# A change to a kernel

A Trainium2 kernel in raw Bass. Each change is traced through the code before it is run; then its result is given, and at the end why.

## The inputs

From the reference program:

~~~python
D_MODEL = 1024
BATCH = 1
SEQ = 1024
DEPTH = 2
GRID_W = 64
CTX_LEN = 256
Q_BLOCK = 128
ROPE_BASE = 10000.0
RMS_EPS = 1e-6
LN_EPS = 1e-5
MLA_HEADS = 8
MLA_Q_LORA = 384
MLA_KV_LORA = 256
MLA_NOPE = 64
MLA_ROPE = 32
MLA_V = 64
MLA_QK = MLA_NOPE + MLA_ROPE
MLA_SCALE = MLA_QK ** -0.5
HEAD_DIM = 64
GQA_HEADS = 8
GQA_KV_HEADS = 2
GQA_GROUP = GQA_HEADS // GQA_KV_HEADS
GQA_SCALE = HEAD_DIM ** -0.5
MIX_WIDTH = MLA_HEADS * MLA_V + GQA_HEADS * HEAD_DIM
IN_SPLITS = (MLA_Q_LORA,
             MLA_Q_LORA + MLA_KV_LORA,
             MLA_Q_LORA + MLA_KV_LORA + MLA_ROPE,
             MLA_Q_LORA + MLA_KV_LORA + MLA_ROPE + GQA_HEADS * HEAD_DIM,
             MLA_Q_LORA + MLA_KV_LORA + MLA_ROPE + (GQA_HEADS + GQA_KV_HEADS) * HEAD_DIM)
IN_COLS = MLA_Q_LORA + MLA_KV_LORA + MLA_ROPE + (GQA_HEADS + 2 * GQA_KV_HEADS) * HEAD_DIM
N_GROUPS = 4
EXPERTS_PER_GROUP = 8
N_EXPERTS = N_GROUPS * EXPERTS_PER_GROUP
TOP_K = 2
D_FF_EXPERT = 512
MOE_BLOCK = 128
def setup_inputs(seed: int = 0) -> dict:
    key = jax.random.key(seed)
    ks = jax.random.split(key, 26)
    f32 = jnp.float32
    L, D = DEPTH, D_MODEL
    def nrm(k, shape, scale):
        return jax.random.normal(k, shape, f32) * scale
    return {
        "x": nrm(ks[0], (BATCH, SEQ, D), 1.0),
        "c": nrm(ks[1], (BATCH, D), 1.0),
        "ctx": nrm(ks[2], (BATCH, CTX_LEN, D), 1.0),
        "c_ctx": nrm(ks[3], (D,), 1.0),
        "w_ada": nrm(ks[4], (L, D, 6 * D), D ** -0.5),
        "b_ada": nrm(ks[5], (L, 6 * D), 0.02),
        "w_in": nrm(ks[6], (L, D, IN_COLS), D ** -0.5),
        "g_q_a": 1.0 + nrm(ks[7], (L, MLA_Q_LORA), 0.02),
        "w_q_b": nrm(ks[8], (L, MLA_Q_LORA, MLA_HEADS * MLA_QK), MLA_Q_LORA ** -0.5),
        "g_kv_a": 1.0 + nrm(ks[9], (L, MLA_KV_LORA), 0.02),
        "w_kv_b": nrm(ks[10], (L, MLA_KV_LORA, MLA_HEADS * (MLA_NOPE + MLA_V)), MLA_KV_LORA ** -0.5),
        "g_gqa_q": 1.0 + nrm(ks[11], (L, HEAD_DIM), 0.02),
        "g_gqa_k": 1.0 + nrm(ks[12], (L, HEAD_DIM), 0.02),
        "w_o": nrm(ks[13], (L, MIX_WIDTH, D), MIX_WIDTH ** -0.5 * BETA),
        "ln1_g": 1.0 + nrm(ks[14], (L, D), 0.02),
        "ln1_b": nrm(ks[15], (L, D), 0.02),
        "w_router_grp": nrm(ks[16], (L, D, N_GROUPS), D ** -0.5),
        "b_router_grp": nrm(ks[17], (L, N_GROUPS), 0.01),
        "w_router_exp": nrm(ks[18], (L, D, N_EXPERTS), D ** -0.5),
        "b_router_exp": nrm(ks[19], (L, N_EXPERTS), 0.01),
        "w_gate": nrm(ks[20], (L, N_EXPERTS, D, D_FF_EXPERT), D ** -0.5),
        "w_up": nrm(ks[21], (L, N_EXPERTS, D, D_FF_EXPERT), D ** -0.5),
        "w_down": nrm(ks[22], (L, N_EXPERTS, D_FF_EXPERT, D), D_FF_EXPERT ** -0.5 * BETA),
        "ln2_g": 1.0 + nrm(ks[23], (L, D), 0.02),
        "ln2_b": nrm(ks[24], (L, D), 0.02),
    }
def setup_inputs(seed=0):
    import zlib
    import numpy as np
    out = dict(_drawn_inputs(seed))
    spreads = {}
    factors = {'ctx': 4.284,
     'g_q_a': 8.0,
     'g_kv_a': 8.0,
     'g_gqa_q': 8.0,
     'g_gqa_k': 8.0,
     'b_router_grp': 8.0,
     'b_router_exp': 6.266}
    for name, (base, spread) in spreads.items():
        noise = np.random.default_rng([zlib.crc32(name.encode()), seed]).standard_normal(out[name].shape)
        drawn = base * np.exp(spread * noise) if base else spread * noise
        out[name] = __import__('jax').numpy.asarray(drawn.astype(out[name].dtype))
    for name, factor in factors.items():
        out[name] = (out[name] * factor).astype(out[name].dtype)
    return out
~~~

## The kernel

This version passes the check below. Parts that the changes do not touch are left out, as marked.

~~~python
import numpy as np
import concourse.bass as bass
from concourse import mybir
from contextlib import ExitStack, contextmanager
F32 = mybir.dt.float32
I32 = mybir.dt.int32
F32R = mybir.dt.float32r
ALU = mybir.AluOpType
ACT = mybir.ActivationFunctionType
AX = mybir.AxisListType
P = 128
D = 1024
SEQ = 1024
CTX = 256
DEPTH = 2
KC = D // P
CT = CTX // P
LT = SEQ // P
NT = CT + LT
# ... lines 20 to 26 left out
H_GQA, H_KV, HD = 8, 2, 64
# ... lines 28 to 34 left out
NGRP, PER, NE, TOPK, FF = 4, 8, 32, 2, 512
# ... lines 36 to 39 left out
AD_N, AD_Q, AD_K, AD_BUF = 1024, 256, 2, 4
# ... lines 41 to 46 left out
        self.eng, self.sem, self.base, self.n = eng, sem, 0, 0
# ... lines 48 to 66 left out
def projections(nc, A, S, C, R, layer):
# ... lines 68 to 70 left out
    with ExitStack() as cx:
# ... lines 72 to 74 left out
        def sem(name, start=1):
            return new_semaphore(f"{name}{layer}", start)
# ... lines 77 to 121 left out
        else:
# ... lines 123 to 134 left out
            gate_loaded, late_gate = sem("gate_loaded", 0), sem("late_gate", 0)
# ... lines 136 to 138 left out
        w_loaded, x_loaded, z_loaded = sem("w_loaded"), sem("x_loaded"), [sem(f"z_loaded{n}", 0) for n in range(3)]
# ... lines 140 to 158 left out
        def _(sp):
# ... lines 160 to 200 left out
            else:
                sp.wait_ge(old_x, 16)
                sp.wait_ge(gate_loaded, 16)
# ... lines 204 to 206 left out
            sp.dma_start(w_q[:, :, :], A["w_q_b"][layer].rearrange("(a p) n -> p a n", p=P)).then_inc(w_loaded, 16)
            sp.dma_start(w_kv[:, :, :], A["w_kv_b"][layer].rearrange("(a p) n -> p a n", p=P)).then_inc(w_loaded, 16)
# ... lines 209 to 213 left out
            if first_layer:
                sp.wait_ge(ad_out, AD_STEPS + 1)
                ada = S["ada"].rearrange("s (i j n) -> s i j n", j=4, n=AD_Q)
                for j in range(4):
                    sp.dma_start(ada[:, :, j, :], ad_row[32 * j:32 * j + 2, :, :]).then_inc(ad_stored, 16)
# ... lines 219 to 222 left out
        def _(pool):
# ... lines 224 to 232 left out
            if first_layer:
# ... lines 234 to 239 left out
                for j in range(4):
                    pool.dma_start(ad_row[32 * j:32 * j + 2, :, :], bias[j].partition_broadcast(2)).then_inc(ad_bias, 16)
# ... lines 242 to 244 left out
            with nc.allow_non_contiguous_dma(reason="a few thousand column entries"):
                if not first_layer:
                    for s in range(2):
                        for n, part in enumerate((0, 1)):
                            o = layer * 6 * D + part * D
                            pool.dma_start(mod[:, s, n, :], S["ada"][s, o:o + D].rearrange("(a p) -> p a", p=P)).then_inc(prep, 16)
                pool.dma_start(g_col[:, 0:3], A["g_q_a"][layer].rearrange("(a p) -> p a", p=P)).then_inc(prep, 16)
                pool.dma_start(g_col[:, 3:5], A["g_kv_a"][layer].rearrange("(a p) -> p a", p=P)).then_inc(prep, 16)
            pool.dma_start(r_a[:, 0, :], A["g_gqa_q"][layer].partition_broadcast(P)).then_inc(prep, 16)
            pool.dma_start(r_a[:, 1, :], A["g_gqa_k"][layer].partition_broadcast(P)).then_inc(prep, 16)
# ... lines 255 to 289 left out
        def _(act):
# ... lines 291 to 298 left out
            def load_x(t):
# ... lines 300 to 304 left out
                act.dma_start(xt[:, :], src.rearrange("(t p) n -> t p n", p=P)[bass.ds(at, 1)]
                              .rearrange("a p n -> p (a n)")).then_inc(x_loaded, 16)
# ... lines 307 to 368 left out
            if first_layer:
                with nc.allow_non_contiguous_dma(reason="two vectors in columns"):
                    act.dma_start(ad_c[:, 0, :], A["c_ctx"].rearrange("(p a) -> p a", a=KC)).then_inc(ad_small, 16)
                    act.dma_start(ad_c[:, 1, :], A["c"][0].rearrange("(p a) -> p a", a=KC)).then_inc(ad_small, 16)
            if first_layer:
                load_x(0)
            else:
                load_old(0)
                o = (layer - 1) * 6 * D + 5 * D
                act.dma_start(cbc[:, 0, :], S["ada"][0, o:o + D].partition_broadcast(P)).then_inc(gate_loaded, 16)
                act.dma_start(cbc[:, 2, :], A["ln2_g"][layer - 1].partition_broadcast(P)).then_inc(rows_loaded, 16)
                act.dma_start(cbc[:, 3, :], A["ln2_b"][layer - 1].partition_broadcast(P)).then_inc(rows_loaded, 16)
                act.dma_start(cbc[:, 1, :], S["ada"][1, o:o + D].partition_broadcast(P)).then_inc(late_gate, 16)
# ... lines 382 to 392 left out
            nc.scalar.activation(modt[:, CT:NT], mod[:, 1:2].to_broadcast([P, LT, 2, KC]), ACT.Copy).then_inc(modt_ready, 1)
# ... lines 394 to 438 left out
        def _(dve):
            ch = Chain(dve, dve_step)
            def turn(dst, src, heads, half, table, tile):
# ... lines 442 to 446 left out
                for part in range(2):
                    for h in range(2):
                        o, i = part * 2 * half + h * half, part * 2 * half + (1 - h) * half
                        last = ch.step(nc.vector.tensor_tensor(b[:, :, o:o + half], src[:, :, i:i + half],
                                                               sin[:, :, o:o + half], ALU.mult))
                dve.wait_ge(dve_step, last + 1)
# ... lines 453 to 511 left out
            def part_b2(t, g):
                dve.wait_ge(q_stored, 16 * NST * t + 1)
                for n, dst in enumerate((kT, kT, qT, qT)):
                    h0 = 4 * (n % 2)
                    dve.wait_ge(hi_done, 4 * t + n + 2)
                    nc.vector.tensor_tensor(dst[1][:, h0:h0 + 4, :], tp[n % 2][0:QK, :, :],
                                            dst[0][:, h0:h0 + 4, :].bitcast(F32), ALU.subtract).then_inc(freed[n % 2], 1)
# ... lines 519 to 526 left out
            def gated(t):
                dve.wait_ge(y_used, t + 2)
                gate = 0 if isinstance(t, int) and t < CT else 1
                nc.vector.tensor_tensor(cu[:, :], cu[:, :], cbc[:, gate, :], ALU.mult).then_inc(c_step, 1)
# ... lines 531 to 540 left out
            def center(t):
                dve.wait_ge(mv_ready, t + 2)
                dve.wait_ge(x_ready, t + 1)
                nc.vector.scalar_tensor_tensor(cn[:, :], cu[:, :], cmv[:, 0:1], cbc[:, 2, :], ALU.subtract, ALU.mult).then_inc(c_centered, 1)
# ... lines 545 to 567 left out
            if not first_layer:
                dve.wait_ge(gate_loaded, 16)
# ... lines 570 to 596 left out
            def fold():
                dve.wait_ge(w_loaded, 33)
                dve.wait_ge(t_loaded, 33)
                for k in range(3):
                    ch.step(nc.vector.tensor_scalar(w_q[:, k, :], w_q[:, k, :], g_col[:, k:k + 1], None, ALU.mult))
                for k in range(2):
                    ch.step(nc.vector.tensor_scalar(w_kv[:, k, :], w_kv[:, k, :], g_col[:, 3 + k:4 + k], None, ALU.mult))
            def tile(t, ahead, nxt, first=False, last=False):
# ... lines 605 to 607 left out
                part_a2(t - 1, t + 2 if ahead else None)
                assert ch.n == A2
                if first:
                    fold()
                    ch.start(PRE)
                    ch.n = A2
                part_b1(t - 1, g, t + 2 if ahead else None, t + 1 if nxt else None)
# ... lines 615 to 618 left out
                if last:
# ... lines 620 to 631 left out
            tile(NT - 1, False, False, last=True)
# ... lines 633 to 636 left out
        def _(pe):
# ... lines 638 to 640 left out
            def part_x(t, taken):
                if first_layer:
                    pe.wait_ge(x_loaded, 16 * (t + 1) + 1)
# ... lines 644 to 650 left out
            def groups(jobs, taken, between=None):
                for n, job in enumerate(jobs):
                    b = n % 2
                    bank_free(b, taken + n // 2)
                    for k, (src, rows) in enumerate(job):
                        ins = nc.tensor.transpose(tp[b][0:rows, k, :], src, ident[:, :])
# ... lines 657 to 732 left out
            def tile(t, first=False, last=False):
# ... lines 734 to 754 left out
                if last:
# ... lines 756 to 762 left out
            tile(NT - 1, last=True)
# ... lines 764 to 767 left out
def attention(nc, S, C, layer):
    G0 = H_MLA // 2
    first_layer = layer < DEPTH - 1
    U = []
    for pair in range(HEADS // 2):
        if first_layer:
            U.append((pair, 0, CT, CT))
        for half in range(2):
            U.append((pair, CT + half * LT // 2, LT // 2, NT))
    LATENT = [u for u in range(len(U)) if U[u][3] == NT]
# ... lines 778 to 780 left out
    def place(u):
        return U[u] + (U[u][2] * P,)
    def ahead(u, k):
        if U[u][3] != NT:
# ... lines 785 to 793 stand in the diff
            return []
        n = LATENT.index(u)
        if k == 6 and n + 1 < len(LATENT):
            return ([u + 1] if U[u + 1][3] == CT else []) + [LATENT[n + 1]]
        return []
    early = [0, 1] if first_layer else [0]
    begun = [(v, s) for v in early for s in range(2 * U[v][2])] + [(LATENT[1], s) for s in range(2)]
    T_BEFORE = {(v, s): early.index(v) for v in early for s in range(2 * U[v][2])}
    T_BEFORE.update({(LATENT[1], s): len(early) for s in range(2)})
    turns = list(early)
# ... lines 804 to 811 stand in the diff
    def rows_set(u):
        return 16 * sum(2 * U[w][2] for w in range(u % QR, u + 1, QR))
    def inverted(u, k):
        if U[u][3] != NT or u == 0:
# ... lines 816 to 823 left out
    PRO = A_NO[LATENT[1], 1] + 1
    with ExitStack() as cx:
# ... lines 826 to 828 left out
        def sem(n):
            return new_semaphore(f"at_{n}{layer}", 0)
# ... lines 831 to 848 left out
        k_loaded, g_loaded, v_loaded = [[sem(f"k_loaded{s}{x}") for x in range(2)] for s in range(2)], [sem(f"g_loaded{x}") for x in range(2)], sem("v_loaded")
# ... lines 850 to 860 left out
        def load_q(eng, u, x):
# ... lines 862 to 866 left out
            else:
                h = 2 * (pair - G0)
                rows = P if x == 0 else HD
                src = S["q_gqa"][t0:t0 + na, 0:rows, h:h + 2, :]
                dst = q[0:rows, s, x, 0:na]
# ... lines 872 to 923 left out
        def _(pe):
            def begin(v, s):
                pair, t0, na, kb, nq = place(v)
                a, h, n = s // 2, s % 2, A_NO[v, s]
                if s == 0:
                    pe.wait_ge(q_loaded[v % QR][0], 16 * (v // QR + 1))
                    if pair < G0:
                        pe.wait_ge(k_loaded[pair % 2][0], 16 * (pair // 2 + 1))
                    else:
                        pe.wait_ge(g_loaded[0], 16)
                if n >= PRO:
                    pe.wait_ge(max_done, n)
                elif n >= 2:
                    pe.wait_ge(max_done, n - 1)
                bank = score_bank(n)
                if T_BEFORE[v, s]:
                    pe.wait_ge(nm_out, T_BEFORE[v, s])
                if pair < G0:
                    qq, kk = q[0:QK, v % QR, 0, a, h, :], km[0:QK, pair % 2, 0, h, :]
                else:
                    qq, kk = q[:, v % QR, 0, a, h, :], kg[:, (pair - G0) // 2, :]
                for lo, hi in SC:
                    if lo < kb * P:
                        hi = min(hi, kb * P)
                        ins = nc.tensor.matmul(bank[:, lo:hi], qq, kk[:, lo:hi], start=True, stop=True)
                ins.then_inc(a_full, 1)
# ... lines 950 to 955 left out
            def scores(u, k):
# ... lines 957 to 970 left out
                for h in range(2):
# ... lines 972 to 978 left out
                    for m, (kk, qq) in enumerate(passes):
                        ins = nc.tensor.matmul(st[:, j % 2, h, 0:nq], kk, qq, start=(m == 0), stop=(m == len(passes) - 1))
                ins.then_inc(s_full, 1)
            def values(u, k):
                pair, t0, na, kb, nq = place(u)
                j = AT[u] + k
                if j == 0:
                    pe.wait_ge(v_loaded, 16)
# ... lines 987 to 1001 left out
            for v in early:
                for s in range(2 * U[v][2]):
                    begin(v, s)
                turn(v)
            for s in range(2):
                begin(LATENT[1], s)
            pe.wait_ge(ones_set, 3)
            for u in range(len(U)):
                for k in range(U[u][3]):
# ... lines 1011 to 1013 left out
                    for v, s in ahead(u, k):
                        begin(v, s)
                    if k == 0 and u > 0:
                        for i in range(U[u - 1][3] - 2, U[u - 1][3]):
                            values(u - 1, i)
                    if k == 1 and u > 0:
# ... lines 1020 to 1025 stand in the diff
            sums(u)
        @block.scalar
        def _(act):
            def exponential(u, k):
# ... lines 1030 to 1047 left out
            def take_row(v):
                na, n = U[v][2], T_NO[v]
                act.wait_ge(nm_full, n + 1)
                if n >= 2:
                    w = turns[n - 2]
# ... lines 1053 to 1073 left out
        def _(dve):
            def maximum(v, s):
                kb = U[v][3]
                dve.wait_ge(a_full, A_NO[v, s] + 1)
                nc.vector.tensor_reduce(nm[:, v % 3, s:s + 1], score_bank(A_NO[v, s])[:, 0:kb * P], AX.X, ALU.max, negate=True).then_inc(max_done, 1)
# ... lines 1079 to 1095 left out
            for v, s in begun[:PRO]:
                maximum(v, s)
            for u in range(len(U)):
                for k in range(U[u][3]):
                    for v, s in ahead(u, k):
# ... lines 1101 to 1106 stand in the diff
            nq = U[u][2] * P
            dve.wait_ge(r_full, u + 1)
            dve.wait_ge(ot_ready, u - 1)
            nc.vector.reciprocal(rinv[:, u % 2, 0:nq], op[:, 0:nq]).then_inc(inv_done, 1)
# ... lines 1111 to 1117 left out
        def _(pool):
            pool.wait_ge(k_loaded[0][1], 16)
            pool.wait_ge(q_loaded[2][1], 16)
            pool.dma_start(va[:, :, :], S["v_s"].rearrange("(t p) n -> p t n", p=P)).then_inc(v_loaded, 16)
            pool.dma_start(kg[:, :, :].bitcast(F32), S["k_gqa"][:, 0:H_KV, :]).then_inc(g_loaded[0], 16)
            pool.dma_start(kl[0:HD, :, :].bitcast(F32), S["k_gqa"][0:HD, H_KV:2 * H_KV, :]).then_inc(g_loaded[1], 16)
            for u in range(len(U) - 1):
# ... lines 1125 to 1136 left out
                for h in range(2):
                    pool.dma_start(rinv[VD * h:VD * h + VD, s, 0:nq], S["inv_s"][s, h * nq:(h + 1) * nq].partition_broadcast(VD)).then_inc(r_spread, 16)
# ... lines 1139 to 1143 left out
def norm_steps(nc, dve, ch, u, stats, mv, rs_wait, gain, bias, out, filler):
# ... lines 1145 to 1148 left out
    rstd = rs_wait(nc.vector.bn_aggr(mv[:, :], stats[:, :, :]))
    ch.link(nc.vector.tensor_scalar(u[:, :], u[:, :], mv[:, 0:1], rstd, ALU.subtract, ALU.mult))
    ch.link(nc.vector.tensor_tensor(u[:, :], u[:, :], gain, ALU.mult))
    return nc.vector.tensor_tensor(out, u[:, :], bias, ALU.add)
def pool_rstd(nc, pool, C, mv, veps, rstd, mv_ready, eps_done, rstd_ready, t):
    pool.wait_ge(mv_ready, t + 2)
    nc.gpsimd.tensor_tensor(veps[:, :], mv[:, 1:2], C["eps"][:, 15:16], ALU.add).then_inc(eps_done, 1)
    pool.wait_ge(eps_done, t + 2)
    nc.gpsimd.tensor_tensor(rstd[:, :], veps[:, :], C["mhalf"][:, 0:1], ALU.pow).then_inc(rstd_ready, 1)
def mix_and_route(nc, A, S, C, T, LG, layer):
    first = 0 if layer < DEPTH - 1 else CT
    n_tiles = NT - first
    n_ctx = CT - first
    streams = (0, 1) if n_ctx else (1,)
    NR = NGRP + NE
    WP = 4
    PK = KC // WP
    name = f"{layer}"
    with ExitStack() as cx:
# ... lines 1168 to 1170 left out
        def sem(n):
            return new_semaphore(f"mr_{n}_{name}", 0)
# ... lines 1173 to 1175 left out
        w_r = sb("w_r", [P, KC, NR])
        b_r = sb("b_r", [P, NR])
        bc = sb("bc", [P, 2, 3, D])
        ln = sb("ln", [P, 2, D])
# ... lines 1180 to 1190 left out
        mv = sb("mv", [P, 2])
        veps = sb("veps", [P, 1])
        rstd = sb("rstd", [P, 1])
        filler = sb("filler", [P, 1])
        tp = [cx.enter_context(nc.psum_tensor(f"mr_tp{b}_{name}", [P, 4, P], F32)) for b in range(2)]
        mps = [cx.enter_context(nc.psum_tensor(f"mr_mp{b}_{name}", [P, D], F32)) for b in range(2)]
# ... lines 1197 to 1209 stand in the diff
        @block.sync
        def _(sp):
            def load(t):
                sp.dma_start(ot[:, t % 2], S["o_s"][t + first]).then_inc(o_loaded[t % 2], 16)
            load(0)
            for p in range(WP):
                part = slice(p * PK, (p + 1) * PK)
                sp.dma_start(w_o[:, part, :], A["w_o"][layer].rearrange("(a p) n -> p a n", p=P)[:, part, :]).then_inc(w_loaded[p], 16)
            load(1)
            for k, tile in T["tiles"].items():
                sp.dma_start(tile[(slice(None),) * len(tile.shape)], C["dram"][k]).then_inc(T["loaded"], 16)
            for t in range(2, n_tiles):
                sp.wait_ge(ol_done, t - 1)
# ... lines 1223 to 1241 stand in the diff
                pool.wait_ge(eps_done, t + 1)
                nc.gpsimd.tensor_tensor(rstd[:, :], veps[:, :], C["mhalf"][:, 0:1], ALU.pow).then_inc(rstd_done, 1)
        @block.scalar
        def _(act):
# ... lines 1246 to 1257 left out
            def load_x(t):
                if layer == 0:
                    src = A["ctx"][0].rearrange("(t p) n -> t p n", p=P)[t] if t < n_ctx else A["x"][0].rearrange("(t p) n -> t p n", p=P)[t - n_ctx]
                else:
                    src = row(S["x_s"], t)
                act.dma_start(xt[:, :], src).then_inc(x_loaded, 16)
            load_x(0)
            take_o(0)
            for p in range(WP):
                part = slice(p * PK, (p + 1) * PK)
                act.wait_ge(w_loaded[p], 16)
                nc.scalar.activation(wh[:, part, :], w_o[:, part, :], ACT.Copy).then_inc(wh_done, 1)
            take_o(1)
            for t in range(n_tiles):
                if t > 0:
                    take_h(t - 1)
                if t + 2 < n_tiles:
                    take_o(t + 2)
                if t + 1 < n_tiles:
# ... lines 1277 to 1280 left out
                act.wait_ge(x1_ready, t + 1)
                act.dma_start(row(S["x_s"], t), x1[:, :]).then_inc(x1_stored, 16)
            take_h(n_tiles - 1)
            act.wait_ge(x1_stored, 16 * n_tiles)
            act.wait_ge(h_stored, 16 * n_tiles)
        @block.tensor
        def _(pe):
# ... lines 1288 to 1292 left out
            def half(t, n):
# ... lines 1294 to 1304 left out
            def route(t):
# ... lines 1306 to 1308 left out
                for k in range(KC):
                    ins = nc.tensor.matmul(rp[:, 0:NR], hT[:, k, :], w_r[:, k, :], start=(k == 0), stop=(k == KC - 1))
# ... lines 1311 to 1319 left out
            for t in range(1, n_tiles):
                if t >= 2:
                    turn(t - 2)
                pe.wait_ge(ol_done, t + 1)
# ... lines 1324 to 1332 stand in the diff
                turn(t)
                route(t)
        @block.vector
        def _(dve):
            def rest_o(t):
                dve.wait_ge(oh_done, t + 1)
                nc.vector.tensor_tensor(ol[:, t % 2], ot[:, t % 2], oh[:, t % 2].bitcast(F32), ALU.subtract).then_inc(ol_done, 1)
            def logits(t):
                dve.wait_ge(r_full, t + 1)
                nc.vector.tensor_tensor(LG[:, t + first, :], rp[:, 0:NR], b_r[:, :], ALU.add).then_inc(r_taken, 1)
            def norm(t):
                stream = 0 if t < n_ctx else 1
                for n in range(2):
                    dve.wait_ge(mix_full, 2 * t + n + 1)
                    nc.vector.tensor_tensor(u[:, n * 512:(n + 1) * 512], mps[t % 2][:, n * 512:(n + 1) * 512],
                                            bc[:, stream, 0, n * 512:(n + 1) * 512], ALU.mult).then_inc(gated, 1)
                dve.wait_ge(gated, 2 * t + 2)
                dve.wait_ge(x_loaded, 16 * (t + 1))
# ... lines 1351 to 1353 left out
                    nc.vector.bn_stats(stats[:, n, :], u[:, n * 512:(n + 1) * 512]).then_inc(stats_done, 1)
                dve.wait_ge(stats_done, 2 * t + 2)
                nc.vector.memset(filler[:, :], 0.0)
                nc.vector.bn_aggr(mv[:, :], stats[:, :, :]).then_inc(mv_ready, 1)
# ... lines 1358 to 1366 stand in the diff
                    dve.wait_ge(t_full, 2 * t)
# ... lines 1368 to 1373 stand in the diff
            def fold(n, s):
                nc.vector.scalar_tensor_tensor(z[:, :], bc[:, s, 2, :], 1.0, ln[:, 1, :], ALU.add, ALU.mult).then_inc(folded, 1)
                dve.wait_ge(folded, 3 * n + 1)
                nc.vector.tensor_tensor(bc[:, s, 1, :], bc[:, s, 1, :], z[:, :], ALU.add).then_inc(folded, 1)
                nc.vector.scalar_tensor_tensor(bc[:, s, 2, :], bc[:, s, 2, :], 1.0, ln[:, 0, :], ALU.add, ALU.mult).then_inc(folded, 1)
                dve.wait_ge(folded, 3 * n + 3)
            rest_o(0)
            for p in range(WP):
                dve.wait_ge(wh_done, p + 1)
# ... lines 1383 to 1393 stand in the diff
            logits(n_tiles - 1)
def routing(nc, S, C, tables, R, layer):
    t0 = 0 if layer < DEPTH - 1 else CT
    nt = NT - t0
    nb = n_blocks(nt)
    MAXB = nt
    with ExitStack() as cx:
# ... lines 1401 to 1403 left out
        def sem(n, start=1):
            return new_semaphore(f"rt_{n}{layer}", start)
# ... lines 1406 to 1414 left out
        ex = sb("ex", [P, nt, NGRP])
        ohg = sb("ohg", [P, nt, NGRP])
        oh = [sb(f"oh{k}", [P, nt, PER]) for k in range(TOPK)]
        sel = sb("sel", [P, nt, NGRP, PER])
        leg = sb("leg", [P, nt, PER])
        E = [sb(f"E{k}", [P, nt, NGRP, PER]) for k in range(TOPK)]
        cnt = sb("cnt", [P, nt, NE])
        before = sb("before", [P, nt + 1, NE])
# ... lines 1423 to 1442 left out
        slots_ready, ids_done, begun = sem("slots_ready"), sem("ids_done"), sem("begun", 0)
# ... lines 1444 to 1446 left out
        def _(sp):
            sp.sem_inc(begun, 1)
# ... lines 1449 to 1466 left out
        def _(dve):
# ... lines 1468 to 1477 left out
            lg = LG[:, :, 0:NGRP]
            le = LG[:, :, NGRP:NGRP + NE].rearrange("p t (g x) -> p t g x", g=NGRP)
            dve.wait_ge(tables["loaded"], 16 * len(T) * (layer + 1))
            dve.wait_ge(begun, 1)
            ch.link(V.tensor_reduce(m[:, :], lg, AX.X, ALU.max))
            V.tensor_tensor(ex[:, :, :], lg, wide(m[:, :], NGRP), ALU.subtract).then_inc(shifted, 1)
            first_equal(ohg[:, :, :], lg, m[:, :], T["rev"][:, PER - NGRP:PER], NGRP)
            ch.link(V.tensor_tensor(sel[:, :, :, :], le, ohg[:, :, :].unsqueeze(3).to_broadcast([P, nt, NGRP, PER]), ALU.mult))
# ... lines 1486 to 1490 left out
            V.tensor_tensor(e2[:, :], m2[:, :], m1[:, :], ALU.subtract).then_inc(shifted, 1)
            first_equal(oh[1][:, :, :], leg[:, :, :], m2[:, :], T["rev"][:, :], PER)
            for k in range(TOPK):
                ch.link(V.tensor_tensor(E[k][:, :, :, :], ohg[:, :, :].unsqueeze(3).to_broadcast([P, nt, NGRP, PER]),
                                        oh[k][:, :, :].unsqueeze(2).to_broadcast([P, nt, NGRP, PER]), ALU.mult))
# ... lines 1496 to 1528 left out
            ch.link(V.tensor_tensor(dest[:, :, :], dest[:, :, :], off[:, :, :], ALU.subtract))
# ... lines 1530 to 1533 left out
            ch.link(V.scalar_tensor_tensor(first[:, :], T["odd"][:, 0:nj], steps_half[:, 0:1], T["half"][:, 0:nj], ALU.mult, ALU.add))
# ... lines 1535 to 1559 left out
def experts(nc, A, S, C, R, layer):
    nb = n_blocks(NT if layer < DEPTH - 1 else LT)
    turns = (nb + 1) // 2
    FC = FF // P
    PK = 4
    LO0 = 5
    PIECES, USES = 6, 5
    with ExitStack() as cx:
# ... lines 1568 to 1570 left out
        def sem(n, start=1):
            return new_semaphore(f"ex_{n}{layer}", start)
# ... lines 1573 to 1575 left out
        xb = sb("xb", [P, 2, D])
# ... lines 1577 to 1589 left out
        raw_full = [[sem(f"raw_full{u}{p}", 0) for p in range(PIECES)] for u in range(2)]
        x_loaded = [sem(f"x_loaded{u}", 0) for u in range(2)]
        hi_done, lo_done, piece_used = sem("hi_done"), sem("lo_done", LO0), sem("piece_used")
        x_turned, xh_done, xl_done = sem("x_turned"), sem("xh_done"), sem("xl_done")
# ... lines 1594 to 1600 stand in the diff
        @block.gpsimd
        def _(pool):
            def rows_in(u, b):
                pool.indirect_dma_start(xb[:, u, :], None, S["h_s"][:, :], bass.IndirectOffsetOnAxis(R["src"][:, b:b + 1], 0),
                                        bounds_check=NT * P - 1, oob_is_err=False).then_inc(x_loaded[u], 16)
            def piece(u, b, p):
                w = A["w_gate" if p < 2 else "w_up" if p < 4 else "w_down"]
                w = w.rearrange("l e (r a) n -> (l e r) (a n)", r=2 * P)
                pool.indirect_dma_start(wr[:, u, p].rearrange("p a n -> p (a n)"), None, w,
# ... lines 1610 to 1618 stand in the diff
            for b in range(nb):
                u = b % 2
                with pool.If(b < n):
# ... lines 1622 to 1630 left out
        def _(sp):
            n = filled(sp)
            for b in range(nb):
                u = b % 2
                with sp.If(b < n):
                    for p in range(PIECES):
                        sp.wait_ge(raw_full[u][p], 16 * (b // 2 + 2))
                    sp.wait_ge(x_loaded[u], 16 * (b // 2 + 2))
# ... lines 1639 to 1641 left out
        def _(pe):
            def turn_x(u, loads, k):
                if k == 0:
                    pe.wait_ge(x_loaded[u], 16 * loads)
                for c in range(4):
                    ins = nc.tensor.transpose(tx[k][:, c, :], xb[:, u, bass.ts(4 * k + c, P)], C["ident"][:, :])
# ... lines 1648 to 1688 left out
            with pe.Fori(0, turns) as i:
# ... lines 1690 to 1704 left out
        def _(act):
# ... lines 1706 to 1725 left out
            with act.Fori(0, turns) as i:
# ... lines 1727 to 1749 left out
        def _(dve):
            def rest_x(b, k):
                dve.wait_ge(xh_done, 2 * b + k + 2)
                nc.vector.tensor_tensor(xl[:, 4 * k:4 * k + 4, :], tx[k][:, :, :], xh[:, 4 * k:4 * k + 4, :].bitcast(F32),
                                        ALU.subtract).then_inc(xl_done, 1)
            def rest_h(b, k):
                dve.wait_ge(hh_done, 2 * b + k + 2)
                nc.vector.tensor_tensor(hl[:, 2 * k:2 * k + 2, :], th[k][:, 0:2, :], hh[:, 2 * k:2 * k + 2, :].bitcast(F32),
                                        ALU.subtract).then_inc(hl_done, 1)
            def low(b, u, p):
# ... lines 1760 to 1765 stand in the diff
            for p in range(4):
                low(0, 0, p)
            with dve.Fori(0, turns) as i:
# ... lines 1769 to 1786 left out
def combine(nc, A, S, C, R, layer, out):
    t0 = CT
    nt = NT - t0
    with ExitStack() as cx:
# ... lines 1791 to 1793 left out
        def sem(n):
            return new_semaphore(f"cb_{n}{layer}", 0)
        y = sb("y", [P, nt, TOPK, D])
        x = sb("x", [P, nt, D])
        bc = sb("bc", [P, 3, D])
# ... lines 1799 to 1804 left out
        mv = sb("mv", [P, 2, 2])
# ... lines 1806 to 1808 left out
        y_loaded, x_loaded = [sem(f"y_loaded{t}") for t in range(nt)], [sem(f"x_loaded{t}") for t in range(nt)]
        gate_loaded, norm_loaded, out_stored = sem("gate_loaded"), sem("norm_loaded"), [sem(f"out_stored{b}") for b in range(2)]
        weights_spread, summed, gated, added, stats_done = sem("weights_spread"), sem("summed"), sem("gated"), sem("added"), sem("stats_done")
        mv_ready, eps_done, rstd_done = sem("mv_ready"), sem("eps_done"), sem("rstd_done")
        centered, x2_ready = sem("centered"), sem("x2_ready")
        block = cx.enter_context(nc.Block())
        @block.gpsimd
        def _(pool):
            def spread(t):
                pool.wait_ge(mv_ready, t + 1)
                nc.gpsimd.tensor_tensor(veps[:, :], mv[:, t % 2, 1:2], C["eps"][:, 15:16], ALU.add).then_inc(eps_done, 1)
# ... lines 1820 to 1834 left out
        def _(act):
            c0 = layer * 6 * D + 5 * D
            xs = S["x_s"].rearrange("(t p) n -> t p n", p=P)
            act.dma_start(x[:, 0, :], xs[t0]).then_inc(x_loaded[0], 16)
            act.dma_start(bc[:, 0, :], S["ada"][1, c0:c0 + D].partition_broadcast(P)).then_inc(gate_loaded, 16)
            act.dma_start(bc[:, 1, :], A["ln2_g"][layer].partition_broadcast(P)).then_inc(norm_loaded, 16)
            act.dma_start(bc[:, 2, :], A["ln2_b"][layer].partition_broadcast(P)).then_inc(norm_loaded, 16)
            for t in range(1, nt):
                act.dma_start(x[:, t, :], xs[t0 + t]).then_inc(x_loaded[t], 16)
# ... lines 1844 to 1859 left out
        def _(dve):
            dve.wait_ge(gate_loaded, 16)
            def stats_of(t):
                w = u[:, t % 2, :]
                for n in range(2):
                    cols = slice(n * 512, (n + 1) * 512)
                    dve.wait_ge(summed, 2 * t + n + 1)
                    nc.vector.tensor_tensor(u[:, t % 2, cols], ps[t % 2][:, cols], bc[:, 0, cols], ALU.mult).then_inc(gated, 1)
                dve.wait_ge(gated, 2 * t + 2)
                dve.wait_ge(x_loaded[t], 16)
# ... lines 1870 to 1875 left out
                nc.vector.bn_aggr(mv[:, t % 2, :], stats[:, t % 2, :, :]).then_inc(mv_ready, 1)
            def norm(t):
                dve.wait_ge(mv_ready, t + 1)
                nc.vector.scalar_tensor_tensor(z[:, t % 2, :], u[:, t % 2, :], mv[:, t % 2, 0:1], bc[:, 1, :], ALU.subtract, ALU.mult).then_inc(centered, 1)
                dve.wait_ge(centered, t + 1)
# ... lines 1881 to 1883 left out
                nc.vector.scalar_tensor_tensor(x2[:, t % 2, :], z[:, t % 2, :], rstd[:, t % 2:t % 2 + 1], bc[:, 2, :], ALU.mult, ALU.add).then_inc(x2_ready, 1)
# ... lines 1885 to 1891 left out
TABLES = ("rev", "edges", "upto", "odd", "half", "step_no", "slot", "place", "row")
CONSTS = ("ident", "tri", "ones", "mhalf", "eps")
def backbone(nc, A, consts, out, stop=None):
    S = {}
    def dram(name, shape):
        S[name] = nc.dram_tensor(name, shape, F32, kind="Internal").ap()
# ... lines 1898 to 1900 left out
    dram("ada", [2, DEPTH * 6 * D])
# ... lines 1902 to 1909 left out
    with ExitStack() as cx:
        C = {k: cx.enter_context(nc.sbuf_tensor(f"c_{k}", list(consts[k].shape), F32)) for k in CONSTS}
        C["dram"] = consts
        R = {"lg": cx.enter_context(nc.sbuf_tensor("logits", [P, NT, NGRP + NE], F32)),
             "wt": cx.enter_context(nc.sbuf_tensor("weights", [P, TOPK, NT], F32)),
             "src": cx.enter_context(nc.sbuf_tensor("row_from", [P, NJ], I32)),
# ... lines 1916 to 1928 left out
        for layer in range(DEPTH):
            projections(nc, A, S, C, R, layer)
# ... lines 1931 to 1935 left out
            with ExitStack() as tx:
                tables = {"loaded": tables_loaded, "tiles": {k: tx.enter_context(nc.sbuf_tensor(f"t_{k}{layer}", list(consts[k].shape), F32)) for k in TABLES}}
                mix_and_route(nc, A, S, C, tables, R["lg"], layer)
# ... lines 1939 to 1943 left out
            experts(nc, A, S, C, R, layer)
        combine(nc, A, S, C, R, DEPTH - 1, out)
    return S
_INS = ["x", "c", "ctx", "c_ctx", "w_ada", "b_ada", "w_in", "g_q_a", "w_q_b", "g_kv_a", "w_kv_b", "g_gqa_q", "g_gqa_k",
        "w_o", "ln1_g", "ln1_b", "w_router_grp", "b_router_grp", "w_router_exp", "b_router_exp",
        "w_gate", "w_up", "w_down", "ln2_g", "ln2_b"]
def constants():
# ... lines 1951 to 1963 left out
    c["half"] = all_rows(P * (step // 2))
# ... lines 1965 to 1972 left out
    for name, dim in (("rope_mla", ROPE), ("rope_gqa", HD)):
        half = dim // 2
        inv = (f(ROPE_BASE) ** (-(np.arange(0, half, 2, dtype=f) / f(half)))).astype(f)
        ang = (rc[:, :, None] * inv).astype(f).astype(np.float64)
        cos, sin = np.cos(ang).astype(f), np.sin(ang).astype(f)
        t = np.zeros((NT, P, 2, 2, 2, half // 2), f)
        t[:, :, 0] = 1.0
        for p in range(2):
            for h in range(2):
                t[CT:, :, 0, p, h] = cos[p].reshape(LT, P, -1)
# ... lines 1983 to 1985 left out
def kernel(**inputs):
# ... lines 1987 to 1989 left out
    arrays, A, consts = {}, {}, {}
    for name in _INS:
        a = np.ascontiguousarray(inputs[name])
        arrays[f"in_{name}"] = a
        A[name] = nc.dram_tensor(f"in_{name}", a.shape, mybir.dt.from_np(a.dtype), kind="ExternalInput").ap()
    for name, a in constants().items():
        arrays[f"const_{name}"] = a
        consts[name] = nc.dram_tensor(f"const_{name}", a.shape, F32, kind="ExternalInput").ap()
# ... lines 1998 to 2001 left out
~~~

## The check

Each version is built for the chip and then run in the instruction-level simulator with its race detector on. The run must end, and the outputs must be finite and agree with the reference within bounds. A version can fail by a data race, a semaphore race, a deadlock, NaN or inf, wrong values, a read of memory that it has not written, or a refusal by the build. The simulator fills memory that was never written with NaN and refuses most reads of bytes that still belong to an earlier tile. The race detector takes semaphore waits and drains, with what follows from them, as order. Queue order serves between TensorE's matmuls and transposes, except in the row-tile case below; on another engine it does not order a compute instruction's write after an earlier compute instruction's read, whatever the distance. It also counts as data races, when nothing orders them, two engines on one PSUM bank and 32-partition quadrant, reads included; two matmuls from different row tiles of one tiling mode into one bank and quadrant; and two Pool instructions in which different Q7 cores both read or both write the same 16 partitions, the cores being counted from each operand's start partition. A wait on an engine's compute instruction covers its earlier compute instructions. Most reads of SBUF or PSUM bytes last written under another tensor's name are refused, padding included.

## Change 1, to the kernel above

~~~diff
--- before.py
+++ after.py
@@ -785,9 +785,16 @@
             return []
         n = LATENT.index(u)
         if k < 6 and n + 1 < len(LATENT):
-            return [(LATENT[n + 1], k + 2)] + ([(u + 1, k - 2)] if k >= 2 and U[u + 1][3] == CT else [])
+            return [(LATENT[n + 1], k + 2)]
         if k >= 8 and n + 2 < len(LATENT):
             return [(LATENT[n + 2], k - 8)]
+        return []
+    def context_ahead(u, k):
+        if U[u][3] != NT or k not in (2, 5):
+            return []
+        for v, half in ((u + 2, 0), (u + 1, 2)):
+            if v < len(U) and U[v][3] == CT:
+                return [(v, half + (k == 5))]
         return []
     def turned(u, k):
         if U[u][3] != NT:
@@ -804,8 +811,8 @@
     for u in range(len(U)):
         for k in range(U[u][3]):
             turns += turned(u, k)
-            begun += ahead(u, k)
-            T_BEFORE.update({vs: len(turns) for vs in ahead(u, k)})
+            begun += ahead(u, k) + context_ahead(u, k)
+            T_BEFORE.update({vs: len(turns) for vs in ahead(u, k) + context_ahead(u, k)})
     A_NO = {vs: n for n, vs in enumerate(begun)}
     T_NO = {v: n for n, v in enumerate(turns)}
     assert len(A_NO) == len(begun) == sum(2 * unit[2] for unit in U) and len(T_NO) == len(U)
@@ -1020,6 +1027,8 @@
                         sums(u - 1)
                     for i in held(u, k):
                         values(u, i)
+                    for v, s in context_ahead(u, k):
+                        begin(v, s)
             u = len(U) - 1
             for i in range(U[u][3] - 2, U[u][3]):
                 values(u, i)
@@ -1101,6 +1110,8 @@
                         maximum(v, s)
                     if k > 0:
                         accumulate(u, k)
+                    for v, s in context_ahead(u, k):
+                        maximum(v, s)
                     for w in inverted(u, k):
                         invert(w)
             u = len(U) - 1
@@ -1197,13 +1208,13 @@
         rp = cx.enter_context(nc.psum_tensor(f"mr_rp_{name}", [P, 512], F32))
         w_loaded, o_loaded = [sem(f"w_loaded{p}") for p in range(WP)], [sem(f"o_loaded{b}") for b in range(2)]
         wh_done, wl_done, oh_done, ol_done = sem("wh_done"), sem("wl_done"), sem("oh_done"), sem("ol_done")
-        gate_loaded, v_loaded, x_loaded = sem("gate_loaded"), sem("v_loaded"), sem("x_loaded")
+        gate_loaded, v_loaded = [[sem(f"{n}_loaded{stream}") for stream in range(2)] for n in ("gate", "v")]
+        ln_loaded, r_loaded, x_loaded = sem("ln_loaded"), sem("r_loaded"), sem("x_loaded")
         mix_full, gated, added, stats_done = sem("mix_full"), sem("gated"), sem("added"), sem("stats_done")
         mv_ready, eps_done, rstd_done, centered = sem("mv_ready"), sem("eps_done"), sem("rstd_done"), sem("centered")
         folded, x1_ready, h_ready = sem("folded"), sem("x1_ready"), sem("h_ready")
         x1_stored, h_stored = sem("x1_stored"), sem("h_stored")
         t_full, t_taken, r_full, r_taken = sem("t_full"), sem("t_taken"), sem("r_full"), sem("r_taken")
-        V_LOADS = 2 * len(streams) + 6
         block = cx.enter_context(nc.Block())
         def row(ap, t):
             return ap.rearrange("(t p) n -> t p n", p=P)[t + first]
@@ -1223,19 +1234,20 @@
                 load(t)
         @block.gpsimd
         def _(pool):
-            def rows(part, n, done):
+            def row_of(stream, part, n, done):
                 c0 = layer * 6 * D + part * D
-                for stream in streams:
-                    pool.dma_start(bc[:, stream, n, :], S["ada"][stream, c0:c0 + D].partition_broadcast(P)).then_inc(done, 16)
-            rows(2, 0, gate_loaded)
-            pool.dma_start(ln[:, 0, :], A["ln1_g"][layer].partition_broadcast(P)).then_inc(v_loaded, 16)
-            pool.dma_start(ln[:, 1, :], A["ln1_b"][layer].partition_broadcast(P)).then_inc(v_loaded, 16)
-            rows(4, 2, v_loaded)
-            rows(3, 1, v_loaded)
-            pool.dma_start(w_r[:, :, 0:NGRP], A["w_router_grp"][layer].rearrange("(p a) n -> p a n", a=KC)).then_inc(v_loaded, 16)
-            pool.dma_start(w_r[:, :, NGRP:NR], A["w_router_exp"][layer].rearrange("(p a) n -> p a n", a=KC)).then_inc(v_loaded, 16)
-            pool.dma_start(b_r[:, 0:NGRP], A["b_router_grp"][layer].partition_broadcast(P)).then_inc(v_loaded, 16)
-            pool.dma_start(b_r[:, NGRP:NR], A["b_router_exp"][layer].partition_broadcast(P)).then_inc(v_loaded, 16)
+                pool.dma_start(bc[:, stream, n, :], S["ada"][stream, c0:c0 + D].partition_broadcast(P)).then_inc(done, 16)
+            pool.wait_ge(w_loaded[0], 16)
+            pool.dma_start(ln[:, 0, :], A["ln1_g"][layer].partition_broadcast(P)).then_inc(ln_loaded, 16)
+            pool.dma_start(ln[:, 1, :], A["ln1_b"][layer].partition_broadcast(P)).then_inc(ln_loaded, 16)
+            for stream in streams:
+                row_of(stream, 4, 2, v_loaded[stream])
+                row_of(stream, 3, 1, v_loaded[stream])
+                row_of(stream, 2, 0, gate_loaded[stream])
+            pool.dma_start(w_r[:, :, 0:NGRP], A["w_router_grp"][layer].rearrange("(p a) n -> p a n", a=KC)).then_inc(r_loaded, 16)
+            pool.dma_start(w_r[:, :, NGRP:NR], A["w_router_exp"][layer].rearrange("(p a) n -> p a n", a=KC)).then_inc(r_loaded, 16)
+            pool.dma_start(b_r[:, 0:NGRP], A["b_router_grp"][layer].partition_broadcast(P)).then_inc(r_loaded, 16)
+            pool.dma_start(b_r[:, NGRP:NR], A["b_router_exp"][layer].partition_broadcast(P)).then_inc(r_loaded, 16)
             for t in range(n_tiles):
                 pool.wait_ge(mv_ready, t + 1)
                 nc.gpsimd.tensor_tensor(veps[:, :], mv[:, 1:2], C["eps"][:, 15:16], ALU.add).then_inc(eps_done, 1)
@@ -1324,9 +1336,9 @@
                 if t >= 2:
                     pe.wait_ge(gated, 2 * (t - 1))
                 half(t, 0)
-                if t == 2:
-                    pe.wait_ge(v_loaded, 16 * V_LOADS)
                 if t >= 2:
+                    if t == 2:
+                        pe.wait_ge(r_loaded, 64)
                     route(t - 2)
                 half(t, 1)
             for t in range(n_tiles - 2, n_tiles):
@@ -1358,9 +1370,11 @@
                 if t + 2 < n_tiles:
                     rest_o(t + 2)
                 dve.wait_ge(mv_ready, t + 1)
+                last = t == n_tiles - 1
                 nc.vector.scalar_tensor_tensor(hs[:, :], u[:, :], mv[:, 0:1], bc[:, stream, 2, :], ALU.subtract, ALU.mult).then_inc(centered, 1)
-                nc.vector.scalar_tensor_tensor(z[:, :], u[:, :], mv[:, 0:1], ln[:, 0, :], ALU.subtract, ALU.mult).then_inc(centered, 1)
-                dve.wait_ge(centered, 2 * t + 2)
+                if not last:
+                    nc.vector.scalar_tensor_tensor(z[:, :], u[:, :], mv[:, 0:1], ln[:, 0, :], ALU.subtract, ALU.mult).then_inc(centered, 1)
+                dve.wait_ge(centered, 2 * t + 1 if last else 2 * t + 2)
                 dve.wait_ge(rstd_done, t + 1)
                 if t > 0:
                     dve.wait_ge(h_stored, 16 * t)
@@ -1368,6 +1382,9 @@
                 nc.vector.scalar_tensor_tensor(h[:, :].rearrange("p (a q) -> p q a", a=KC), hs[:, :].rearrange("p (q a) -> p q a", a=KC),
                                                rstd[:, 0:1], bc[:, stream, 1, :].rearrange("p (q a) -> p q a", a=KC),
                                                ALU.mult, ALU.add).then_inc(h_ready, 1)
+                if last:
+                    nc.vector.scalar_tensor_tensor(z[:, :], u[:, :], mv[:, 0:1], ln[:, 0, :], ALU.subtract, ALU.mult).then_inc(centered, 1)
+                    dve.wait_ge(centered, 2 * t + 2)
                 if t > 0:
                     dve.wait_ge(x1_stored, 16 * t)
                 nc.vector.scalar_tensor_tensor(x1[:, :], z[:, :], rstd[:, 0:1], ln[:, 1, :], ALU.mult, ALU.add).then_inc(x1_ready, 1)
@@ -1383,11 +1400,17 @@
                 part = slice(p * PK, (p + 1) * PK)
                 nc.vector.tensor_tensor(wl[:, part, :], w_o[:, part, :], wh[:, part, :].bitcast(F32), ALU.subtract).then_inc(wl_done, 1)
             rest_o(1)
-            dve.wait_ge(v_loaded, 16 * V_LOADS)
-            for n, s in enumerate(streams):
-                fold(n, s)
-            dve.wait_ge(gate_loaded, 16 * len(streams))
+            dve.wait_ge(ln_loaded, 32)
             for t in range(n_tiles):
+                if t in (0, n_ctx):
+                    stream = 0 if t < n_ctx else 1
+                    dve.wait_ge(v_loaded[stream], 32)
+                    if t > 0:
+                        dve.wait_ge(x1_ready, t)
+                    fold(len(streams) - 2 + stream, stream)
+                    dve.wait_ge(gate_loaded[stream], 16)
+                if t == 1:
+                    dve.wait_ge(r_loaded, 64)
                 norm(t)
                 if t > 0:
                     logits(t - 1)
@@ -1594,7 +1617,7 @@
         silu_done, hm_ready, h_turned, hh_done, hl_done = sem("silu_done"), sem("hm_ready"), sem("h_turned"), sem("hh_done"), sem("hl_done")
         y_full, y_out, y_left = sem("y_full"), sem("y_out", 2), sem("y_left", 2)
         y_stored = [sem(f"y_stored{u}", 0) for u in range(2)]
-        x_cleared = sem("x_cleared")
+        x_cleared = [sem(f"x_cleared{u}") for u in range(2)]
         block = cx.enter_context(nc.Block(no_gpsimd_drain=True))
         def filled(eng):
             return eng.value_load(R["blk"][0:1, 0:1], min_val=1, max_val=nb)
@@ -1610,9 +1633,8 @@
                                         bass.IndirectOffsetOnAxis(R["wi"][:, p % 2, b:b + 1], 0),
                                         bounds_check=DEPTH * NE * 2 * P - 1, oob_is_err=False).then_inc(raw_full[u][p], 16)
             n = filled(pool)
-            nc.gpsimd.memset(xb[:, :, :], 0.0).then_inc(x_cleared, 1)
-            pool.wait_ge(x_cleared, 2)
             for u in range(2):
+                pool.wait_ge(x_cleared[u], 2)
                 rows_in(u, u)
                 for p in range(PIECES):
                     piece(u, u, p)
@@ -1760,6 +1782,8 @@
                 q = (2 * u + p) % 4
                 dve.wait_ge(hi_done, PIECES * b + p + 2)
                 nc.vector.tensor_tensor(wl[:, q], wr[:, u, p], wh[:, q].bitcast(F32), ALU.subtract).then_inc(lo_done, 1)
+            for u in range(2):
+                nc.vector.memset(xb[:, u, :], 0.0).then_inc(x_cleared[u], 1)
             n = filled(dve)
             rest_x(0, 0)
             rest_x(0, 1)
~~~

### Trace

1. The hunks, in order:
 - Attention schedule: `ahead` loses its context item. `context_ahead` returns one item at k = 2 and one at k = 5. `begun` and `T_BEFORE` take both lists.
 - Attention PE: `begin` for context items moves to the end of step k.
 - Attention DVE: `maximum` for them moves after `accumulate`. This touches q, km/kg, the score bank, nm, `a_full`, `max_done` and `nm_out`.
 - mix semaphores: `gate_loaded` and `v_loaded` become one per stream; `ln_loaded` and `r_loaded` are new; `V_LOADS` goes.
 - mix Pool: waits `w_loaded[0]`, then loads in a new order.
 - mix PE: `r_loaded` 64 at t == 2.
 - mix DVE `norm`: in the last tile the z instruction comes after h.
 - mix DVE loop: fold per stream, with new waits.
 - experts: the xb memset moves from Pool to DVE, with `x_cleared[u]`.

2. Is every context unit still begun exactly once? In layer 0, U runs 0 ctx, 1, 2 latent, 3 ctx, 4, 5 latent, and so on, up to 21 ctx, 22, 23.
 - u=1: u+2=3 is context, giving (3,0) at k=2 and (3,1) at k=5.
 - u=2: u+2=4 is latent and u+1=3 is context, giving (3,2) and (3,3).
 - u=4 and 5 give (6,0..3). u=19 and 20 give (21,0..3).
 - u=22: 24 fails `v < len(U)` and 23 is latent, so nothing. u=23: nothing.
 
 The assertion on `len(A_NO)` holds. In layer 1 there are no context units and the list is always empty.

3. Do PE and DVE follow `begun`? Both run `ahead(u, k)` and then `context_ahead(u, k)` inside step k, as the list does. In layer 0 `PRO` is 4+8+2 = 14, and that prefix is unchanged.

4. Can the score bank be overwritten early? For n >= PRO, `pe.wait_ge(max_done, n)` requires all n earlier maxima. At u=1, k=2, (2,4) is followed by (3,0), which waits for the maximum of (2,4); DVE issues that before `accumulate`. The next `begin`, (2,5) at k=3, waits for the maximum of (3,0), which stands behind `accumulate(1, 2)`. Does this form a cycle? The body of `accumulate` and the PE call of `scores` are left out. What can be seen is that the context maximum needs only `a_full`, and that PE has already issued its values and sums for the step. No printed wait closes a cycle.

5. nm has three slots, `v % 3`. At u=1, k=2, unit 3 writes slot 0, last used by unit 0. `turns` is then [0, 1], so `T_BEFORE` is 2 and PE waits `nm_out` 2 before the matmul whose `a_full` releases the maximum. The transpose that read unit 0's slot is behind that. Unit 2 holds slot 2 until its turn at u=1, k=6. Unit 4 takes slot 1 at u=1, k=8, after unit 1's turn. Unit 5 takes slot 2 at u=2, k=8, after unit 2's turn. Unit 3 is turned at u=2, k=6, after (3,3) at k=5. At u=4, k=2, (6,0) takes slot 0 with `turns` = [0,1,2,3,4], so it waits for 5 turns, unit 3 among them. No slot is overwritten live.

6. Are q and k present at the earlier time? `begin` waits `q_loaded` and `k_loaded` at s == 0, and (3,0) and (6,0) still come first in their units. A late load therefore stalls and cannot be read as stale. Could the stall be endless? (3,0) needs pair 1's k slot 1 at first count. (6,0) at u=4, k=2 needs pair 2 in slot 0, last used by unit 2, whose work ends at about u=3. Unit 7, also of pair 2, already needed it at u=4, k=8. The loader's guards are left out. The natural releases, units 2 or 3, precede u=4, but a guard that waits on something in the middle of u=4 would hang. This remains a small open risk.

7. mix, Pool: `pool.wait_ge(w_loaded[0], 16)` is met by SP's first weight load, issued after `load(0)` with no wait. No cycle. Counts: `ln_loaded` takes two DMAs = 32; each `v_loaded[stream]` two = 32; each gate one = 16; `r_loaded` four = 64. Every wait is for the full total, which the Trainium skill's DMA page requires for data to have landed.

8. mix, readers. w_r is read in `route`; PE waits `r_loaded` 64 before `route(0)`. b_r is read in `logits(0)`, at t=1 after `norm(1)`; DVE waits 64 at t == 1. ln is first read in `fold`, after `ln_loaded` 32. The bc rows 1 and 2 are waited for per stream before `fold`, and row 0 before `norm`. Layer 1: `n_ctx` = 0, t=0 gives stream 1, whose semaphores are the ones filled, and fold index 1-2+1 = 0. Layer 0: index 0 at t=0 and index 1 at t=2; the waits on `folded` are 1, 3, then 4, 6, against three increments each.

9. Does the second `fold` race on z? It writes z at t=2; the last reader is x1 of tile 1. `dve.wait_ge(x1_ready, t)` waits 2, which is exactly tiles 0 and 1. `fold` ends with 3n+3, so its own z read is complete before `norm` writes z. It writes bc rows of stream 1, which no earlier tile reads. Closed.

10. Last tile, t = n_tiles-1: earlier tiles gave 2t increments of `centered`; hs makes 2t+1, waited before h. Then z makes 2t+2, waited before x1. Is z's write ordered after tile t-1's x1 read? `mv_ready` t+1 is a DVE increment issued after that x1, and a wait on it covers earlier instructions. u, mv and rstd have no later writer: Pool's rstd write for this tile is behind `rstd_done`. h does not read z. ACT waits `x1_ready` before its last `take_h`; of ACT's stores DVE needs only `x1_stored` 16t and `h_stored` 16t, both of earlier tiles. No cycle appears.

11. experts: semaphores start at 1, so one memset each brings `x_cleared[u]` to 2. Pool waits 2 for each u before `rows_in(u, u)`, so the gather cannot pass the memset. PE reads xb after `x_loaded[u]`, hence after both. Rows that a bounds check skips in these first gathers hold zero, under xb's own name. Both memsets are unconditional and precede DVE's other waits, so Pool cannot starve. DVE may write fp32 SBUF. Whether xb's earlier tenant is finished depends on the block boundary, whose lines are left out.

12. Is there room for the semaphores? mix gains four and experts one. The skill gives 256 per core. `new_semaphore` is left out, so the total cannot be formed.

13. Weighing: no fault follows from the printed lines. The riskiest new access is the second `fold` writing z, closed by `dve.wait_ge(x1_ready, t)`. Next is the early nm slot of unit 3, closed by the `nm_out` wait from `T_BEFORE`. What remains is a loader guard in attention that may depend on the later step, which would be a hang. The forecast is a pass.

Verdict before the run: it passes the check (chance of passing: 80 in 100).

### Result

The version passed the check. It also gave the right result on a Trainium2 chip.

## Why change 1 passed

A near version failed with a semaphore race:

~~~text
SemaphoreRace: Pool (I-8385) waits for semaphore $132 ex_x_cleared0 >= 2, which can be met by DVE (I-11414) (incremented it to 1), DVE (I-11415) (incremented it to 2) and also by DVE (I-11414) (incremented it to 1), SP (I-8370) (incremented it to 3): on hardware the wait may pass after either.
~~~

From that version to this one:

~~~diff
--- before.py
+++ after.py
@@ -1618,5 +1618,5 @@
         y_full, y_out, y_left = sem("y_full"), sem("y_out", 2), sem("y_left", 2)
         y_stored = [sem(f"y_stored{u}", 0) for u in range(2)]
-        x_cleared = sem("x_cleared")
+        x_cleared = [sem(f"x_cleared{u}") for u in range(2)]
         block = cx.enter_context(nc.Block(no_gpsimd_drain=True))
         def filled(eng):
@@ -1635,5 +1635,5 @@
             n = filled(pool)
             for u in range(2):
-                pool.wait_ge(x_cleared, u + 2)
+                pool.wait_ge(x_cleared[u], 2)
                 rows_in(u, u)
                 for p in range(PIECES):
@@ -1784,5 +1784,5 @@
                 nc.vector.tensor_tensor(wl[:, q], wr[:, u, p], wh[:, q].bitcast(F32), ALU.subtract).then_inc(lo_done, 1)
             for u in range(2):
-                nc.vector.memset(xb[:, u, :], 0.0).then_inc(x_cleared, 1)
+                nc.vector.memset(xb[:, u, :], 0.0).then_inc(x_cleared[u], 1)
             n = filled(dve)
             rest_x(0, 0)
~~~

The place that could most easily have broken is the handover of the `xb` clearing from Pool to DVE in `experts`. There, `sem` defaults to `start=1`. The message shows that this start is an SP increment (I-8370) that can land after DVE's.

The near version put both memsets on one `x_cleared`, so three increments could arrive. The wait the message names is `pool.wait_ge(x_cleared, u + 2)` at u = 0, value 2. It can be met by DVE I-11414 and I-11415, or by I-11414 and SP I-8370. The rule for this `>=` wait, whose increments are of 1 each, is that an increment which the wait did not count must be ordered after that wait or after the increments that it counted; by the message, SP's is ordered after neither. Both listed sets contain I-11414, likely the memset of slot 0, so harm to data is not shown; the near version on a chip is not run.

Here `x_cleared = [sem(f"x_cleared{u}") for u in range(2)]` gives each semaphore two printed increments, SP's and one memset's. `pool.wait_ge(x_cleared[u], 2)` needs both, in either order, so `rows_in(u, u)` follows its own memset. The kernel before the change also had two increments (SP's and the single Pool memset's) and a wait for 2.

In `mix_and_route` the new waits on `ln_loaded`, `v_loaded`, `gate_loaded` and `r_loaded` take full totals: 32, 32, 16 and 64. The second `fold` is held by `dve.wait_ge(x1_ready, t)`.

The trace in hindsight. Step 11 decided it: one memset per semaphore and a wait for 2. Its words "semaphores start at 1" are false. The message shows DVE taking the semaphore to 1 first and SP's start increment landing later. The conclusion survives because 2 is the full total. The step did not ask what one shared semaphore would permit.

Recounts agree: in layer 0 `PRO` is 14, the turns before (6,0) are five, `folded` waits are 1, 3, 4 and 6, and mix gains four semaphores.

Steps 4, 6, 11 and 12 rested partly on left-out lines: `accumulate`, the loader guards, the block boundary before `xb`, and `new_semaphore`. The pass settles for the simulator, and the chip run for that run, that no guard hangs, and the build that the semaphores fit.

To carry over. When a producer's one increment is split into several on a semaphore whose start value is itself an unordered increment, list every set of increments that can reach each wait. A semaphore per slot, waited for at its full total, leaves one set.
